# Two-layer transformer block with four mixed attention branches and an MLP

A Trainium2 kernel in raw Bass, and a series of changes to it. Each change is traced through the code, then its result is given.

`plan` describes the whole block as items with an engine, a cost, an order and needs, and `arrange` places them one at a time into a stream for each engine. The sync queue loads weight units into four `raw` slots, the scalar engine copies them to `w_hi`, the vector engine writes the remainder to `w_lo`, and PE multiplies them in chunks. Projection jobs alternate between the two halves of `ps_d`, guarded by `set_free`. Transposes, scores and attention products pass through the four banks of `ps_b`, guarded by `bank_full` and `bank_free`. Further counters such as `lo_split`, `unit_done` and `x_landed` order the loads, the splits and the readers.

## The inputs

The reference program's inputs, by name, type and shape:

~~~text
x: float32 [1, 256, 1024]
mem: float32 [1, 256, 1024]
positions: int32 [1, 256]
g_mix: float32 [2, 1024]
w_in: float32 [2, 1024, 10656]
b_gate: float32 [2, 4096]
a_qn: float32 [2, 64]
a_kn: float32 [2, 64]
a_sink: float32 [2, 8]
b_qa_norm: float32 [2, 384]
b_kva_norm: float32 [2, 256]
b_w_uq: float32 [2, 384, 768]
b_w_ukv: float32 [2, 256, 1024]
b_qn: float32 [2, 96]
b_kn: float32 [2, 96]
c_qn: float32 [2, 3, 64]
c_kn: float32 [2, 3, 64]
m_g_mem: float32 [2, 1024]
m_w_kv: float32 [2, 1024, 1024]
m_qn: float32 [2, 128]
m_kn: float32 [2, 128]
w_branch: float32 [2, 4, 512, 1024]
w_out: float32 [2, 1024, 1024]
g_mlp: float32 [2, 1024]
w_up: float32 [2, 1024, 4096]
w_down: float32 [2, 4096, 1024]
~~~

## The kernel

This version passes the check below. Parts that the changes do not touch are left out, as marked.

~~~python
from contextlib import ExitStack
import numpy as np
import concourse.bass as bass
from concourse import mybir
P = 128
F32 = mybir.dt.float32
F32R = mybir.dt.float32r
BF16 = mybir.dt.bfloat16
I32 = mybir.dt.int32
ALU = mybir.AluOpType
ACT = mybir.ActivationFunctionType
AX_X = mybir.AxisListType.X
D, S, DEPTH = 1024, 256, 2
TT = S // P
DC = D // P
HD, HR = 64, 32
A_H, A_KV = 8, 2
B_H, B_Q, B_C, B_R = 8, 384, 256, 32
B_W = HD + B_R
C_G, C_H = 3, 8
M_H, M_D = 4, 128
BW, FF = 512, 4 * D
DILATION = (1, 4, 16)
EPS, NEG, THETA = 1e-6, -1e30, 10000.0
COL = {"aq": 0, "akv": 512, "cq": 768, "ckv": 1152, "c": 1440, "mq": 1440 + 9 * 512, "gate": 1440 + 10 * 512}
N_IN = COL["gate"] + 4 * D
assert S == 2 * P and all(d == 1 or d * P >= S for d in DILATION)
UC, NW = 2, 512
RAW, RING = 4, 4
BANKS = 4
HEADS = "AMBC"
STATS, STAT_W, TOPS = 4, TT * A_H, 64
P_RING, PT_RING = {"C": 2, "": 4}, 2
UPS = FF // NW
GCOL = {"g_mix": 0, "g_mlp": DC, "m_g_mem": 2 * DC, "b_qa_norm": 3 * DC, "b_kva_norm": 3 * DC + 3,
        "m_qn": 3 * DC + 5, "m_kn": 3 * DC + 6, "b_qn": 3 * DC + 7, "b_kn": 3 * DC + 8}
GROW = {"aq": 0, "ak": HD, "bq": 8 * HD, "kr": 8 * HD + B_R}
GROW.update({"cq%d" % g: (2 + g) * HD for g in range(C_G)})
GROW.update({"ck%d" % g: (2 + C_G + g) * HD for g in range(C_G)})
GROW_W = 8 * HD + 2 * B_R
SCALE = {"A": HD ** -0.5, "B": B_W ** -0.5, "C": HD ** -0.5, "M": M_D ** -0.5}
MASK = {("A", 0): (0, P), ("A", 1): (P, S), ("B", 0): (0, P), ("B", 1): (P + S, S),
        ("C", 0): (P + 2 * S, C_G * P), ("C", 1): (P + 2 * S + C_G * P, C_G * S)}
MASK_W = P + 2 * S + C_G * (P + S)
STAT = {"h": ("h", 0), "y": ("r", 0), "lat": ("r", 0), "lat3": ("r", 3), "m": ("r", 0), "r0": ("r", 0), "r1": ("r", 4)}
LOADS = 7
ALL_LOADS = 9 * DEPTH - 1
FREQ = HD // 2 + B_R // 2
class Item:
    def __init__(self, kind, engine, cost, order, needs, a, since=0.0):
        self.since = since
        self.kind, self.engine, self.cost, self.order, self.needs, self.a = kind, engine, cost, order, needs, a
        self.opens, self.closed_by = 0, []
        self.banks, self.uses = [], []
        self.end = None
LOOK = {"PE": 0.1, "ACT": 0.25, "DVE": 0.25, "POOL": 0.0, "DMA": 0.0}
def arrange(items):
    hop = 0.15
    free = {"PE": 0.0, "ACT": 0.0, "DVE": 0.0, "POOL": 14.5, "DMA": 2.4}
    placed = {e: [] for e in free}
    missing, followers = {}, {}
    waiting = {e: [] for e in free}
    for it in items:
        missing[it] = len(it.needs)
        for before, _ in it.needs:
            followers.setdefault(before, []).append(it)
        if not it.needs:
            waiting[it.engine].append((it.since, it))
    bank_use, bank_closer = [0] * BANKS, [None] * BANKS
    left = len(items)
    def open_banks(n):
        ready = sorted((0.0 if bank_closer[b] is None else bank_closer[b].end + hop, b) for b in range(BANKS)
                       if bank_closer[b] is None or bank_closer[b].end is not None)
        return ready[:n] if len(ready) >= n else None
    while left:
        best = None
        for e, them in waiting.items():
            can = []
            for ready, it in them:
                begin = max(ready, free[e])
                if it.opens:
                    banks = open_banks(it.opens)
                    if banks is None:
                        continue
                    begin = max(begin, banks[-1][0])
                can.append(((begin, it.order), ready, it))
            pick = None
            if can:
                soon = min(c[0][0] for c in can) + LOOK[e]
                pick = min((c for c in can if c[0][0] <= soon), key=lambda c: (c[0][1], c[0][0]))
            if pick and (best is None or pick[0][0] < best[0][0]):
                best = pick
        (begin, _), ready, it = best
        waiting[it.engine].remove((ready, it))
        if it.opens:
            for k, (_, b) in enumerate(sorted(open_banks(it.opens), key=lambda r: r[1])):
                it.banks.append(b)
                it.uses.append(bank_use[b])
                bank_use[b] += 1
                bank_closer[b] = it.closed_by[k]
        it.end = begin + it.cost
        free[it.engine] = it.end
        placed[it.engine].append(it)
        left -= 1
        for after in followers.get(it, ()):
            missing[after] -= 1
            if not missing[after]:
                at = max(b.end + (lag if lag is not None else 0.0 if b.engine == after.engine else hop)
                         for b, lag in after.needs)
                at = max(at, after.since)
                waiting[after.engine].append((at, after))
    return placed
def act_cost(n, pointers=0):
    return 0.19 + n / 1200 + 0.09 * pointers
def dve_cost(n):
    return 0.155 + n / 960
def plan():
# ... lines 118 to 122 left out
    axis = [0.0]
    def item(kind, engine, cost, needs, order=None, chain=None, since=0.0, **a):
        it = Item(kind, engine, cost, axis[0] if order is None else order,
                  [b if isinstance(b, tuple) else (b, None) for b in needs if b is not None], a, since)
        chain = kind if chain is None else chain
        if chain:
            if chain in last_of:
                it.needs.append((last_of[chain], None))
            last_of[chain] = it
        items.append(it)
        return it
    def count(what):
        n[what] += 1
        return n[what] - 1
# ... lines 137 to 140 left out
    class Job:
        pass
    def new_job(w, cn):
        job = Job()
        job.j, job.w, job.cn, job.last, job.taken = len(jobs), w, cn, None, None
        jobs.append(job)
        return job
    def unit(w, row, kn, col, cn, l, stat, chunk, first, last, job=None, up=None, sides=((0, 1),)):
        u = len(units)
        units.append(dict(w=w, l=l, row=row, kn=kn, col=col, cn=cn))
        ahead = axis[0] - 9.0
        load = item("load", "DMA", kn * cn * 512 / 300e3,
                    [unit_chunks[u - RAW]["lo"] if u >= RAW else None], order=ahead, u=u)
        hi = item("hi", "ACT", act_cost(kn * cn), [(load, 2.0), unit_chunks[u - RING]["chunks"][-1] if u >= RING else None],
                  order=ahead, u=u)
        lo = item("lo", "DVE", dve_cost(kn * cn), [hi], order=ahead, u=u)
        own = []
        name, c0 = STAT[stat]
        for i, tts in [(i, tts) for tts in sides for i in range(kn)]:
            c = c0 + chunk + i
            begins, ends = first and i == 0, last and i == kn - 1
            needs = [lo, stat_last[name, c][0]]
            if begins and job is not None and job.j >= 2:
# ... lines 164 to 174 left out
    def again(count_, job):
        for own in unit_chunks[-count_:]:
            for it in list(own["chunks"]):
                a = dict(it.a, n=count("chunk"), tts=(1,))
                other = item("chunk", "PE", it.cost, [own["lo"]], **a)
                stat_last[a["name"], a["c"]][2].append(other)
                own["chunks"].append(other)
                job.last = other
    def pieces(w, rows, col, cn, l, stat, row0=0, chunk0=0, part=None, job=None, fine=False):
        kc = rows // P
        job = new_job(w, cn) if job is None else job
        for k in [0] + list(range(1, UC)) * fine + list(range(UC, kc, UC)):
            if part is None or part[0] <= k < part[1]:
                kn = 1 if fine and k < UC else min(UC, kc - k)
                unit(w, row0 + k * P, kn, col, cn, l, stat, chunk0 + k, k == 0, k + kn == kc, job=job)
        return job
    def norm(job, segs, factor, home=None, **k):
        q, tok = count("norm"), count("tok")
        if home is None:
            home = n["ring"] = (n["ring"] + 1) % 2
        homes[tok] = home
        free = tok_turns.get(home_last.get(home), [])
        home_last[home] = tok
        wide = sum(g["n"] * g["d"] for g in segs) * TT
        rope = k.get("rope") or ("kr" if k.get("keyrope") else None)
        kept = dict(q=q, job=job, segs=segs, tok=tok, rope=rope, joinkey=k.get("joinkey"))
        take = item("take", "ACT", act_cost(wide) + (0.2 if rope == "aq" else 0), [job.last, k.get("copied")] + free, free=free,
                    copied=k.get("copied"), **kept)
        job.taken = take
        sqr = item("square", "ACT", act_cost(wide), [take] + held["sq"], src="D", **kept)
        after_pow = norms[q - STATS]["pow"] if q >= STATS else None
        after_use = norms[q - STATS]["use"] if q >= STATS else None
        cost = sum(dve_cost(g["n"] * g["d"] * TT) + 0.25 for g in segs)
        sm = item("sums", "DVE", cost, [sqr, after_pow, after_use, eps_at.get(factor)], src="D", factor=factor, **kept)
        held["sq"] = [sm]
        w = sum(g["n"] for g in segs) * TT
        pw = item("pow", "POOL", 0.4 + 0.16 * w, [sm], q=q, w=w, src="D", factor=factor)
        tab = None
        if rope:
            rw = B_R if rope in ("bq", "kr") else HD
            i = count("table")
            tab = item("table", "POOL", 0.8, [tables_ready, rotates[i - 2] if i >= 2 else None, (unit_chunks[-1]["load"], 3.0)],
                       i=i, rope=rope, rw=rw, l=k["l"], before=rotates[i - 2] if i >= 2 else None)
        scaled = count("scale")
        sc = item("scale", "DVE", sum(dve_cost(g["n"] * g["d"] * TT) for g in segs), [pw], scaled=scaled, **kept)
        norms.append(dict(pow=pw, use=sc))
        done = sc
        scaled_at[tok] = scaled
        if rope or k.get("joinkey"):
            seg = segs[-1]
            wide = TT * seg["n"] * seg["d"]
            cost = 2 * dve_cost(wide) + 2 * dve_cost(wide // 2) + 0.2 if rope else 0.3
            ready = count("ready")
            done = item("rotate", "DVE", cost, [sc, tab, key_at.get("kr") if k.get("joinkey") else None],
                        table=tab, ready=ready, key=key_at.get("ready"), scaled=scaled, **kept)
            if rope:
                rotates.append(done)
            if k.get("keyrope"):
                key_at["kr"], key_at["ready"] = done, ready
                done = sc
            else:
                tok_ready_at[tok] = ready
        tok_ready_of[tok] = (done, job)
        tok_turns[tok] = []
        return tok
    homes, home_last, scaled_at = {}, {}, {}
    norms, rotates, key_at, eps_at = [], [], {}, {}
    def turn(source, came, c, m, width, dest, mode="plain", gain=None, l=0, order=None, since=0.0, **k):
        blocks = m * TT
        needs = list(came)
        if mode == "split":
            name, c0 = STAT[dest]
            for i in range(m):
                needs += stat_last.get((name, c0 + c + i), (None, None, []))[2]
        else:
            needs += plain_last.get(dest, [])
        t = item("turn", "PE", 0.06 + 0.108 * blocks, needs, order=order, chain="", since=since, source=source, c=c, m=m, width=width, l=l, **k)
        t.opens = 1
        if mode == "split" and gain not in (None, "half"):
            cost = m * act_cost(S, 1)
        else:
            cost = act_cost(m * S, 1 if gain else 0)
        lay = tok_turns.get(home_last.pop(dest, None), []) if dest in home_last else []
        if lay:
            left_homes[dest] = lay
        lay = left_homes.get(dest, []) if c == 0 else []
        soon = (axis[0] if order is None else order) - 3.0
        e = item("evict", "ACT", cost, [t] + lay, order=soon, chain="", lay=lay, of=t, dest=dest, mode=mode, gain=gain, c=c, m=m, width=width, l=l)
        out = e
        if mode == "split":
            out = item("evict_lo", "DVE", m * dve_cost(S) if gain not in (None, "half") else dve_cost(m * S), [e], order=soon,
                       chain="", of=t, hi=e, dest=dest, gain=gain, c=c, m=m, l=l)
            for i in range(m):
                stat_last[name, c0 + c + i] = (out, t, [])
        else:
            plain_turns.setdefault(dest, []).append((out, t))
        t.closed_by = [out]
        if source[0] == "tok":
            tok_turns[source[1]].append(t)
        return out
    left_homes = {}
    def turns(tok, count_, width, dest, mode="plain", gain=None, l=0, order=None):
        plain_turns[dest] = []
        for c in range(0, count_, 2):
            done, job = tok_ready_of[tok]
            turn(("tok", tok), [done], c, min(2, count_ - c), width, dest, mode, gain, l, order=order, home=homes[tok],
                 ready=tok_ready_at.get(tok), scaled=scaled_at.get(tok))
    def row_norm(source, l, factor, came, tt, **k):
        q = count("norm")
        sqr = item("square", "ACT", act_cost(D) + 0.2, list(came) + held["sq"] + [norms[q - STATS]["pow"] if q >= STATS else None],
                   since=8.0, q=q, src=source, tt=tt, l=l, **k)
        sm = item("sums", "DVE", 0.5, [sqr], q=q, src=source, tt=tt, factor=factor)
        held["sq"] = [sm]
        pw = item("pow", "POOL", 0.56, [sm], q=q, w=1, src=source, tt=tt, factor=factor)
        norms.append(dict(pow=pw, use=sm))
        eps_at[factor] = sm
        factor_at[factor] = pw
    factor_at = {}
    def copy_values(job, dest, factor, takes):
        v = count("v")
        it = item("copyv", "ACT", 1.3 if factor else 0.6, [job.last, factor_at.get(factor)], job=job, dest=dest, factor=factor, v=v,
                  takes=takes, root=factor_at.get(factor))
        values_at[dest] = it
        if takes:
            job.taken = it
        return it
# ... lines 301 to 375 left out
    def heads_of(l, branch, heads):
        if branch == "A":
            together = [(h, h + A_H // A_KV) for h in range(A_H // A_KV)]
        elif branch == "C":
            together = [(h, h + 1) for h in range(0, heads, 2)]
        else:
            together = [(h,) for h in range(heads)]
        return [(l, branch, hs, tt, heads) for tt in range(TT) for hs in together]
    def spread(todo, start, end):
        here = axis[0]
        for i, a in enumerate(todo):
            axis[0] = start + (end - start) * i / len(todo)
            head_steps(*a)
        axis[0] = here
    angles = item("angles", "DVE", 2.6, [], order=9.0, since=9.0, shift=0)
    angles = item("angles", "DVE", 2.3, [angles], order=12.0, since=11.0, shift=1)
    sines = item("sines", "ACT", 0.6, [angles], order=12.0)
    tables_ready = item("tables", "DVE", 1.0, [sines], order=12.0)
    masks = item("masks", "DVE", 2.0, [], order=25.0, since=25.0)
    selects = item("selects", "POOL", 5.0, [masks], order=25.0)
    half = DC // 2
    for l in range(DEPTH):
        def x_turns(c0, c1, dest, gain, came, jobs_needed, order=None):
            for c in range(c0, c1, 2):
                turn(("x", jobs_needed), came, c, 2, P, dest, "split", gain, l, order=order,
                     since=0.0 if jobs_needed else (5.0, 5.6, 8.4)[min(c // 2, 2)])
        if l == 0:
            x_turns(0, half, "h", "g_mix", [], ())
            x_turns(half, DC, "h", "g_mix", [], (), order=5.0)
        for tt in range(TT):
            row_norm("x", l, "mix", held["x"], tt, jobs=held["xjobs"])
        for tt in range(TT):
            ld = item("loadmem", "ACT", 0.4, [steps[-1]["pv"] if l else None], since=9.0, tt=tt, pv=steps[-1]["pv"] if l else None)
            row_norm("mem", l, "mem", [(ld, 4.0)], tt)
            held["mem%d" % tt] = ld
        plain = [(held["mem%d" % tt], 4.0) for tt in range(TT)]
        def w_in(col, cn, part=None, job=None, fine=False):
            return pieces("w_in", D, col, cn, l, "h", part=part, job=job, fine=fine)
        aq = w_in(COL["aq"], BW, part=(0, half), fine=l == 0)
        v0 = w_in(COL["c"] + 2 * BW, BW, part=(0, half))
        aq = w_in(COL["aq"], BW, part=(half, DC), job=aq)
        turns(norm(aq, [dict(col=0, n=A_H, d=HD)], "mix", rope="aq", l=l), A_H // 2, 2 * HD, "qA")
        v0 = w_in(COL["c"] + 2 * BW, BW, part=(half, DC), job=v0)
        copy_values(v0, "vC0", "mix", True)
        j = w_in(COL["c"] + 5 * BW, BW)
        copy_values(j, "vC1", "mix", True)
        j = w_in(COL["akv"], 2 * A_KV * HD)
        cp = copy_values(j, "vA", "mix", False)
        turns(norm(j, [dict(col=0, n=A_KV, d=HD)], "mix", rope="ak", copied=cp, l=l), 1, P, "kA")
        for c in range(0, DC, 2):
            turn(("mem", None), plain, c, 2, P, "m", "split", "m_g_mem", l, order=axis[0] - 8.0 + 1.4 * c)
        a_from = axis[0] + 8.0
        j = pieces("m_w_kv", D, 0, BW, l, "m")
        turns(norm(j, [dict(col=0, n=M_H, d=M_D)], "mem", l=l), M_H, M_D, "kM", gain="m_kn", l=l)
        j = pieces("m_w_kv", D, BW, BW, l, "m")
        copy_values(j, "vM", "mem", True)
        j = w_in(COL["cq"], B_Q)
        turns(norm(j, [dict(col=0, n=1, d=B_Q)], "mix", l=l), B_Q // P, P, "lat", "split", "b_qa_norm", l)
        j = w_in(COL["ckv"], B_C + B_R)
        turns(norm(j, [dict(col=0, n=1, d=B_C), dict(col=B_C, n=1, d=B_R)], "mix", keyrope=True, l=l),
              B_C // P, P, "lat3", "split", "b_kva_norm", l)
        j = w_in(COL["mq"], BW)
        turns(norm(j, [dict(col=0, n=M_H, d=M_D)], "mix", l=l), M_H, M_D, "qM", gain="m_qn", l=l)
        m_from = axis[0]
        for i in range(2):
            j = pieces("b_w_uq", B_Q, i * 384, 384, l, "lat")
            turns(norm(j, [dict(col=0, n=4, d=HD, st=B_W), dict(col=HD, n=4, d=B_R, st=B_W)], None, rope="bq", l=l,
                       home="qC%d" % (1 + i)),
                  4, B_W, "qB%d" % i, gain="b_qn", l=l)
        j = w_in(COL["c"] + 8 * BW, BW)
        copy_values(j, "vC2", "mix", True)
        for i in range(2):
            j = pieces("b_w_ukv", B_C, i * 512, 512, l, "lat", chunk0=3)
            cp = copy_values(j, "vB%d" % i, None, False)
            turns(norm(j, [dict(col=0, n=4, d=HD, st=2 * HD)], None, joinkey=True, copied=cp, l=l, home="kC%d" % (1 + i)), 4, B_W, "kB%d" % i,
                  gain="b_kn", l=l)
# ... lines 452 to 498 left out
        for part in ((0, half), (half, DC)):
            for cg in range(2):
                if part[0] == 0:
                    outs.append(new_job("w_out", BW))
                pieces("w_out", D, cg * BW, BW, l, "y", part=part, job=outs[cg])
        half_jobs = []
        came = []
        for cg in range(2):
            rs = item("residual", "DVE", 1.25, [outs[cg].last], job=outs[cg], cg=cg, tts=(0, 2), after=outs[cg].last)
            outs[cg].taken = rs
            half_jobs.append(outs[cg])
            came.append(rs)
            x_turns(cg * half, (cg + 1) * half, "h", "g_mlp", list(came), tuple(half_jobs), order=axis[0] - (2.0 if cg else 8.0))
        axis[0] += 4.0
        for tt in range(TT):
            row_norm("x", l, "mlp", came, tt, jobs=tuple(half_jobs))
        axis[0] -= 4.0
        down = [new_job("w_down", BW) for _ in range(2)]
        def down_units(f, cg):
            if l + 1 == DEPTH and f == UPS - 1 and cg:
                for k in range(0, NW // P, UC):
                    unit("w_down", f * NW + k * P, UC, cg * BW, BW, l, "r%d" % (f % 2), k, False, k + UC == NW // P, job=down[cg],
                         sides=((0,),))
                down[cg].sides = [down[cg].last]
                again(2, down[cg])
                return
            for k in range(0, NW // P, UC):
                unit("w_down", f * NW + k * P, UC, cg * BW, BW, l, "r%d" % (f % 2), k, f == 0 and k == 0,
                     f == UPS - 1 and k + UC == NW // P, job=down[cg])
        for f in range(UPS):
# ... lines 529 to 537 left out
                          root=factor_at["mlp"]) for tt in range(TT)]
            up.opener.closed_by = relus
            ready = count("ready")
            held["sq"] = []
            sqv = item("relusq", "ACT", 1.06, relus + free, up=up, home=home, free=free, ready=ready)
            tok_ready_of[tok], tok_ready_at[tok] = (sqv, None), ready
            if f:
                for cg in range(2):
                    down_units(f - 1, cg)
            turns(tok, NW // P, P, "r%d" % (f % 2), "split", order=axis[0] - 8.0 if f == UPS - 1 else None)
        held["x"], held["xjobs"] = [], ()
        came, half_jobs = [], []
        for cg in range(2):
            down_units(UPS - 1, cg)
            if l + 1 == DEPTH and cg:
                item("residual", "DVE", 0.7, [down[cg].sides[0]], job=down[cg], cg=cg, tts=(0, 1), after=down[cg].sides[0])
                item("residual", "DVE", 0.7, [down[cg].last], job=down[cg], cg=cg, tts=(1, 2), after=down[cg].last)
                continue
            rs = item("residual", "DVE", 1.25, [down[cg].last], job=down[cg], cg=cg, order=axis[0] - 3.0, tts=(0, 2), after=down[cg].last)
            down[cg].taken = rs
            came.append(rs)
# ... lines 559 to 567 left out
def hybrid_block(nc, x, mem, positions, inv_freq, g_mix, w_in, b_gate, a_qn, a_kn, a_sink, b_qa_norm, b_kva_norm,
# ... lines 569 to 598 left out
    with ExitStack() as ctx:
        def sb(name, shape, dt=F32):
            return ctx.enter_context(nc.sbuf_tensor(name, shape, dt))
        def sem(name):
            return ctx.enter_context(nc.semaphore(name))
# ... lines 604 to 615 left out
        prob, probT = sb("prob", [P, P_RING[""], S]), sb("probT", [P, PT_RING, S])
        kr = sb("kr", [P, TT, B_R])
        g_row = sb("g_row", [P, GROW_W])
        g_all = sb("g_all", [P, DEPTH, 3 * DC + 9])
        sink = sb("sink", [P, A_H])
        cos2, sin2 = sb("cos2", [P, TT, HD]), sb("sin2", [P, TT, HD])
        cosr, sinr = sb("cosr", [P, TT, B_R]), sb("sinr", [P, TT, B_R])
        g_cos, g_sin = sb("g_cos", [P, 2, TT, HD]), sb("g_sin", [P, 2, TT, HD])
        mask = sb("mask", [P, MASK_W], BF16)
        no_mask, nothing = sb("no_mask", [P, 1]), sb("nothing", [P, 1])
        ident = sb("ident", [P, P])
        sums, root = sb("sums", [P, STATS, STAT_W]), sb("root", [P, STATS, STAT_W])
        power = sb("power", [P, STAT_W])
        eps_f = {n: sb("eps_" + n, [P, TT]) for n in ("mix", "mlp", "mem")}
        neg_top, part_top = sb("neg_top", [P, TOPS]), sb("part_top", [P, 2, C_G])
        neg_sink = sb("neg_sink", [P, A_H])
        factor = {n: sb("factor_" + n, [P, TT]) for n in ("mix", "mlp", "mem")}
        den, den_sink = sb("den", [P, 2, A_H]), sb("den_sink", [P, 2, A_H])
        rden = sb("rden", [P, A_H])
        at = [0]
        def part(n):
            at[0] += n
            return early[:, (at[0] - n) * S:at[0] * S]
# ... lines 639 to 667 left out
        ps_d = ctx.enter_context(nc.psum_tensor("ps_d", [P, 2, TT, NW], F32))
        ps_b = ctx.enter_context(nc.psum_tensor("ps_b", [P, BANKS, NW], F32))
# ... lines 670 to 695 left out
        def set_value(job):
            return job.j // 2 + 1
        def turned(eng, t):
            eng.wait_ge(bank_full[t.banks[0]], t.a["full"][0])
        def emptied(eng, t):
            eng.wait_ge(bank_free[t.banks[0]], t.a["freed"][0])
        def home_of(home):
            place = tok[:, home] if home in (0, 1) else (q_c if home[0] == "q" else k_c)[:, int(home[2])].rearrange("p c s -> p (c s)")
            return place.rearrange("p (t c) -> p t c", t=TT)
        def gain_of(a, c, wd=P):
            return g_all[0:wd, a["l"], GCOL[a["gain"]] + c:GCOL[a["gain"]] + c + 1]
        def top_of(st):
            return neg_top[:, st["top"]:st["top"] + 1]
        def prob_of(st):
            return exps[st["branch"]][0][:, st["slot"]]
        def row_gains(l):
            return [(g_row[:, GROW[n]:GROW[n] + g.shape[-1]], g) for n, g in
                    (("aq", a_qn[l:l + 1, :]), ("ak", a_kn[l:l + 1, :]),
                     ("cq0", c_qn.rearrange("l g d -> l (g d)")[l:l + 1, :]),
                     ("ck0", c_kn.rearrange("l g d -> l (g d)")[l:l + 1, :]),
                     ("bq", b_qn[l:l + 1, HD:B_W]), ("kr", b_kn[l:l + 1, HD:B_W]))] + [(sink[:], a_sink[l:l + 1, :])]
        x_rows = x.rearrange("b (t p) d -> p (b t) d", p=P)
        @block.sync
        def _(sp):
            at_u = {}
            for u, w in enumerate(units):
                if u >= RAW:
                    sp.wait_ge(lo_split, u - RAW + 1)
                l, r0 = w["l"], w["l"] * rows[w["w"]] + w["row"]
                src = flat[w["w"]][r0:r0 + w["kn"] * P, w["col"]:w["col"] + w["cn"]]
                sp.dma_start(raw[:, u % RAW, 0:w["kn"], 0:w["cn"]], src.rearrange("(k p) n -> p k n", p=P))\
                    .then_inc(raw_landed[u % RAW], 16)
                if u == 2:
                    sp.dma_start(xs[:, :, NW:D], x_rows[:, :, NW:D]).then_inc(x_landed[2], 16)
                if u == 3:
                    sp.dma_start(pos_in.bitcast(I32), positions.rearrange("b (t p) -> p (b t)", p=P),
                                 allow_slow_non_contiguous=True).then_inc(freq_landed, 16)
                    sp.dma_start(inv_in, inv_freq.broadcast_to([P, FREQ])).then_inc(freq_landed, 16)
                if l == 0 and u >= RAW or l and units[u - 1]["l"] < l:
                    at_u[l] = min(at_u.get(l, u), u)
                if l in at_u:
                    if l and u == at_u[l]:
                        sp.wait_ge(gain_table, count["table"] // DEPTH * l)
                    for dst, src in row_gains(l)[2 * (u - at_u[l]):2 * (u - at_u[l]) + 2]:
                        sp.dma_start(dst, src.broadcast_to([P, src.shape[1]]), allow_slow_non_contiguous=True).then_inc(gains_landed, 16)
            to = out.rearrange("b (t p) d -> p (b t) d", p=P)
            first, second = jobs[-2], jobs[-1]
            sp.wait_ge(set_free[first.j % 2], set_value(first))
            sp.dma_start(to[:, :, 0:NW], xs[:, :, 0:NW]).then_inc(stored, 16)
            sp.wait_ge(half_added, 1)
            sp.dma_start(to[:, 0, NW:D], xs[:, 0, NW:D]).then_inc(stored, 16)
            sp.wait_ge(set_free[second.j % 2], set_value(second))
            sp.dma_start(to[:, 1, NW:D], xs[:, 1, NW:D]).then_inc(stored, 16)
            sp.wait_ge(stored, 48)
        @block.gpsimd
        def _(pool):
            nc.gpsimd.memset(no_mask[:], 0.0).then_inc(seeded, 1)
            nc.gpsimd.memset(ident[:], 0.0).then_inc(pool_chain, 1)
            nc.gpsimd.memset(power[:], -0.5)
            nc.gpsimd.memset(g_all[:, :, GCOL["b_qn"]:], 1.0).then_inc(pool_chain, 1)
# ... lines 756 to 767 left out
            for dst, src in loads:
                pool.dma_start(dst, src, allow_slow_non_contiguous=True).then_inc(g_all_landed, 16)
            assert len(loads) == ALL_LOADS
            for it in placed["POOL"]:
# ... lines 772 to 777 left out
                elif it.kind == "table":
# ... lines 779 to 785 left out
                    nc.gpsimd.tensor_tensor(g_cos[:, i % 2, :, 0:rw], c_t[:], gain, ALU.mult)
                    nc.gpsimd.tensor_tensor(g_sin[:, i % 2, :, 0:rw], s_t[:], gain, ALU.mult).then_inc(gain_table, 1)
                elif it.kind == "selects":
                    pool.wait_ge(dve_const, 1)
# ... lines 790 to 804 left out
                        last.then_inc(pool_chain, 1)
                        pool.wait_ge(pool_chain, 3 + second)
        @block.scalar
        def _(act):
            act.dma_start(xs[:, :, 0:2 * P], x_rows[:, :, 0:2 * P]).then_inc(x_landed[0], 16)
            act.dma_start(g_all[:, 0, 0:DC], g_mix[0].rearrange("(c p) -> p c", p=P),
                          allow_slow_non_contiguous=True).then_inc(g_mix_landed, 16)
            act.dma_start(xs[:, :, 2 * P:NW], x_rows[:, :, 2 * P:NW]).then_inc(x_landed[1], 16)
            act.wait_ge(seeded, 1)
            nc.scalar.activation(nothing[:], no_mask[:], ACT.Sin)
            gained = mixed_in = False
            for it in placed["ACT"]:
                a = it.a
                if it.kind == "hi":
                    u = a["u"]
                    kn, cn = units[u]["kn"], units[u]["cn"]
                    act.wait_ge(raw_landed[u % RAW], 16 * (u // RAW + 1))
                    if u >= RING:
                        act.wait_ge(unit_done, unit_chunks[u - RING]["chunks"][-1].a["n"] + 1)
                    nc.scalar.activation(w_hi[:, u % RING, 0:kn, 0:cn], raw[:, u % RAW, 0:kn, 0:cn],
                                         ACT.Copy).then_inc(hi_split, 1)
                elif it.kind == "sines":
                    act.wait_ge(angle_ready, 2)
                    nc.scalar.activation(trig, trig, ACT.Sin).then_inc(trig_ready, 1)
                elif it.kind == "square":
                    slot, src = a["q"] % STATS, a["src"]
                    if a["q"]:
                        act.wait_ge(squares_summed, a["q"])
                    if src == "D":
# ... lines 834 to 839 left out
                        else:
# ... lines 841 to 844 left out
                            of = tile[:, :, 0:w]
                        nc.scalar.activation(to, of, ACT.Square).then_inc(squares, 1)
                    else:
                        if a["q"] >= STATS:
                            act.wait_ge(root_ready, a["q"] - STATS + 1)
                        if src == "x":
                            for c in range(3):
                                act.wait_ge(x_landed[c], 16)
                            for job in a["jobs"]:
                                act.wait_ge(set_free[job.j % 2], set_value(job))
                            of = xs[:, a["tt"]]
                        else:
                            act.wait_ge(mem_landed[a["tt"]], 16 * (a["l"] + 1))
                            of = mem_in[:, a["tt"]]
                        nc.scalar.activation(sq[:], of, ACT.Square, accum_out=sums[:, slot, 0:1]).then_inc(squares, 1)
                elif it.kind == "take":
                    job, seg, tile = a["job"], a["segs"][0], home_of(homes[a["tok"]])
# ... lines 862 to 873 left out
                    else:
                        w = job.cn if seg.get("st") else max(g["col"] + g["n"] * g["d"] for g in a["segs"])
                        last = nc.scalar.activation(tile[:, :, 0:w], ps_d[:, job.j % 2, :, 0:w], ACT.Copy)
                    last.then_inc(set_free[job.j % 2], 1)
                elif it.kind == "evict":
                    t, m, c, wd = a["of"], a["m"], a["c"], a["width"]
                    b = t.banks[0]
                    act.wait_ge(bank_full[b], t.a["full"][0])
                    if (a["gain"] not in (None, "half", "g_mix") or a["gain"] == "g_mix" and a["l"]) and not gained:
                        act.wait_ge(g_all_landed, 16 * ALL_LOADS)
                        gained = True
                    if a["gain"] == "g_mix" and not mixed_in:
                        act.wait_ge(g_mix_landed, 16)
                        mixed_in = True
                    src = ps_b[0:wd, b, 0:m * S].rearrange("p (c s) -> p c s", s=S)
                    for lay in a["lay"]:
                        turned(act, lay)
                    if a["mode"] == "plain":
                        scale = SCALE["A"] if a["dest"][:2] in ("qA", "qC") else 1.0
                        if a["gain"]:
                            scale = gain_of(a, 0, wd)
                        nc.scalar.activation(plain[a["dest"]][0:wd, c:c + m], src, ACT.Copy, scale=scale).then_inc(bank_free[b], 1)
                    else:
                        name, c0 = STAT[a["dest"]]
# ... lines 898 to 912 left out
                elif it.kind == "copyv":
# ... lines 914 to 924 left out
                    for tt in range(TT):
                        last = nc.scalar.activation(values[dest][:, tt], of[:, tt], ACT.Copy, scale=factor[a["factor"]][:, tt:tt + 1])
                    last.then_inc(v_ready if dest == "vA" else set_free[j % 2], 1)
                elif it.kind == "loadmem":
                    if a["pv"] is not None:
# ... lines 930 to 963 left out
                elif it.kind == "relusq":
                    for b, freed_to in zip(a["up"].opener.banks, a["up"].opener.a["freed"]):
                        act.wait_ge(bank_free[b], freed_to)
                    for t in a["free"]:
                        turned(act, t)
                    nc.scalar.activation(tok[:, a["home"]], sq[:], ACT.Square).then_inc(tok_ready, 1)
                else:
                    assert False, it.kind
        @block.vector
        def _(dve):
            chain = [0]
            def link(ins):
                chain[0] += 1
                ins.then_inc(dve_chain, 1)
                dve.wait_ge(dve_chain, chain[0])
            gained = False
            for it in placed["DVE"]:
                a = it.a
                if it.kind == "lo":
# ... lines 983 to 985 left out
                    nc.vector.tensor_tensor(w_lo[:, u % RING, 0:kn, 0:cn], raw[:, u % RAW, 0:kn, 0:cn],
                                            w_hi[:, u % RING, 0:kn, 0:cn].bitcast(F32), ALU.subtract).then_inc(lo_split, 1)
                elif it.kind == "angles":
                    shift = a["shift"]
# ... lines 990 to 1008 left out
                    nc.vector.tensor_scalar(r, r, float(np.float32(3.1415925)), -float(np.float32(3.1415925)),
                                            ALU.min, ALU.max).then_inc(angle_ready, 1)
                    dve.wait_ge(angle_ready, shift + 1)
                elif it.kind == "tables":
# ... lines 1013 to 1115 left out
                elif it.kind == "evict_lo":
# ... lines 1117 to 1125 left out
                    else:
# ... lines 1127 to 1129 left out
                        elif a["gain"] == "g_mix" and not a["l"]:
                            dve.wait_ge(g_mix_landed, 16)
                        for i in range(m):
                            last = nc.vector.scalar_tensor_tensor(out=lo[:, i], in0=src_t[:, i], scalar=gain_of(a, c + i),
# ... lines 1134 to 1209 left out
                elif it.kind == "residual":
                    job, cg, (t0, t1) = a["job"], a["cg"], a["tts"]
                    dve.wait_ge(unit_done, a["after"].a["n"] + 1)
                    xc = xs[:, t0:t1, cg * NW:(cg + 1) * NW]
                    nc.vector.tensor_tensor(xc, ps_d[:, job.j % 2, t0:t1], xc, ALU.add)\
                        .then_inc(half_added if t1 == 1 else set_free[job.j % 2], 1)
                else:
                    assert False, it.kind
        @block.tensor
        def _(pe):
            def idle_turns(n):
                for _ in range(n):
                    nc.tensor.transpose(ps_d[:, 1, 0, 0:P], ident[:], ident[:])
            pe.wait_ge(ident_ready, 1)
            idle_turns(24)
            for it in placed["PE"]:
                a = it.a
                if it is placed["PE"][2]:
                    idle_turns(16)
                for b, closes, count_freed in a["prior"]:
                    if closes is not None and closes.kind == "mask":
                        pe.wait_ge(masked, closes.a["e"] + 1)
                    elif closes is not None:
                        pe.wait_ge(bank_free[b], count_freed)
                if it.kind == "chunk":
                    job, up = a["job"], a["up"]
                    if a["first"] and job is not None and job.j >= 2:
                        pe.wait_ge(set_free[job.j % 2], set_value(job) - 1)
                    emptied(pe, a["turn"])
                    if a["i"] == 0 or 1 not in a["tts"]:
                        pe.wait_ge(lo_split, a["u"] + 1)
                    hi, lo = stat[a["name"]]
                    wh, wl = (w[:, a["u"] % RING, a["i"], 0:a["cn"]] for w in (w_hi, w_lo))
# ... lines 1243 to 1249 left out
                elif it.kind == "turn":
                    (src, i), b, m, wd = a["source"], it.banks[0], a["m"], a["width"]
                    if src == "tok":
                        if a["ready"] is not None:
                            pe.wait_ge(tok_ready, a["ready"] + 1)
                        else:
                            pe.wait_ge(scaled, a["scaled"] + 1)
                    elif src == "x":
                        if not i:
                            pe.wait_ge(x_landed[min(a["c"] // 2, 2)], 16)
                        for job in i:
                            pe.wait_ge(set_free[job.j % 2], set_value(job))
                    elif src == "mem":
                        for tt in range(TT):
                            pe.wait_ge(mem_landed[tt], 16 * (a["l"] + 1))
                    elif src == "o":
                        for on in a["from_groups"]:
                            emptied(pe, on.a["group"]["opener"])
                    elif src == "Y":
                        pe.wait_ge(y_added, a["mixed"].a["added"])
                    for k in range(m * TT):
                        c, tt = a["c"] + k // TT, k % TT
# ... lines 1272 to 1281 left out
                elif it.kind == "scores":
# ... lines 1283 to 1285 left out
                    for st, b in zip(a["sts"], it.banks):
# ... lines 1287 to 1295 left out
                        else:
                            r0 = h % 2 * HD
                            q, k = q_c[r0:r0 + HD, g, h // 2, qs], k_c[r0:r0 + HD, g, h // 2, 0:keys]
                        nc.tensor.matmul(ps_b[:, b, 0:keys], q, k, start=True, stop=True).then_inc(bank_full[b], 1)
                elif it.kind == "pturn":
                    st, b = a["st"], it.banks[0]
                    pe.wait_ge(prob_ready, st["s"] + 1)
                    for k in range(a["m"]):
                        c = a["c"] + k
                        last = nc.tensor.transpose(ps_b[:, b, k * P:(k + 1) * P], prob_of(st)[:, c * P:(c + 1) * P], ident[:])
                    last.then_inc(bank_full[b], 1)
                elif it.kind == "pv":
# ... lines 1308 to 1311 left out
                    if a["first"]:
                        for v in a["values"]:
                            if v.a["takes"]:
                                pe.wait_ge(set_free[v.a["job"].j % 2], set_value(v.a["job"]))
                    for v in a["values"]:
                        if not v.a["takes"] and h % 4 == 0:
                            pe.wait_ge(v_ready, v.a["shared"])
                    d = M_D if branch == "M" else HD
                    vs = {"A": [v_a], "B": [v_b], "M": [v_m], "C": [v_c[:, g] for g in range(C_G)]}[branch]
# ... lines 1321 to 1330 left out
_INS = ["x", "mem", "positions", "inv_freq", "g_mix", "w_in", "b_gate", "a_qn", "a_kn", "a_sink", "b_qa_norm",
        "b_kva_norm", "b_w_uq", "b_w_ukv", "b_qn", "b_kn", "c_qn", "c_kn", "m_g_mem", "m_w_kv", "m_qn", "m_kn",
        "w_branch", "w_out", "g_mlp", "w_up", "w_down"]
def kernel(**inputs):
# ... lines 1335 to 1340 left out
    for name in _INS:
        a = np.ascontiguousarray(inputs[name])
        arrays[f"in_{name}_dram"] = a
        args.append(nc.dram_tensor(f"in_{name}_dram", a.shape, mybir.dt.from_np(a.dtype), kind="ExternalInput").ap())
    out = nc.dram_tensor("out_0_dram", (1, S, D), F32, kind="ExternalOutput").ap()
# ... lines 1346 to 1349 left out
~~~

## The check

Each version is built for the chip and then run in the instruction-level simulator with its race detector on. The run must end, and the outputs must be finite and agree with the reference within bounds. A version can fail by a data race (a PSUM bank conflict among them), a semaphore race, a deadlock, NaN or inf, wrong values, a read of memory that it has not written, or a refusal by the build. The simulator fills memory that was never written with NaN and refuses most reads of bytes that still belong to an earlier tile.

## Change 1, to the kernel above

~~~diff
--- before.py
+++ after.py
@@ -56,7 +56,7 @@
 LOOK = {"PE": 0.1, "ACT": 0.25, "DVE": 0.25, "POOL": 0.0, "DMA": 0.0}
 def arrange(items):
     hop = 0.15
-    free = {"PE": 0.0, "ACT": 0.0, "DVE": 0.0, "POOL": 14.5, "DMA": 2.4}
+    free = {"PE": 0.0, "ACT": 0.0, "DVE": 0.0, "POOL": 14.5, "DMA": 4.0}
     placed = {e: [] for e in free}
     missing, followers = {}, {}
     waiting = {e: [] for e in free}
@@ -149,7 +149,7 @@
         u = len(units)
         units.append(dict(w=w, l=l, row=row, kn=kn, col=col, cn=cn))
         ahead = axis[0] - 9.0
-        load = item("load", "DMA", kn * cn * 512 / 300e3,
+        load = item("load", "DMA", kn * cn * 512 / 190e3,
                     [unit_chunks[u - RAW]["lo"] if u >= RAW else None], order=ahead, u=u)
         hi = item("hi", "ACT", act_cost(kn * cn), [(load, 2.0), unit_chunks[u - RING]["chunks"][-1] if u >= RING else None],
                   order=ahead, u=u)
~~~

The change delays the planner's assumed start of the weight loads from 2.4 to 4.0 and lowers their assumed rate, so `arrange` may order every engine's work differently. Two things are to be checked: whether the `bank_full` and `bank_free` counts waited on match the bank uses of the new order, and whether the engine streams in `placed` can all run to their end without a cycle of waits.

In `arrange` an item that opens banks records them with `it.banks.append(b)` and `it.uses.append(bank_use[b])`, and `bank_closer[b] = it.closed_by[k]` names the item that empties each. `open_banks` offers only a bank, of the four, whose closer is None or already has an `end`. The printed waits carry no number of the old order: an evict takes `b = t.banks[0]` and `t.a["full"][0]` from its turn, and PE takes bank and count from `a["prior"]`. Each bank's uses run opener, closer, next opener, and the counts travel with the items.

The two edited numbers say when a load is assumed to start and how long it lasts. They enter neither `needs` nor the test for an `end`. An item becomes a candidate only when `missing[after]` is zero. Loads are chained by kind, and the sync queue emits them in `units` order. A planned need always names an item placed earlier, and everything ahead on the same queue was also placed earlier. The sync queue's extra wait on `gain_table` stands at the first unit of layer 1, behind MLP units that depend on the attention which the layer 0 tables feed. The placement order is thus an order in which all streams finish.

Verdict: it passes the check.

Result: the version passed the check.

## Change 2, to the kernel above

~~~diff
--- before.py
+++ after.py
@@ -393,15 +393,13 @@
     tables_ready = item("tables", "DVE", 1.0, [sines], order=12.0)
     masks = item("masks", "DVE", 2.0, [], order=25.0, since=25.0)
     selects = item("selects", "POOL", 5.0, [masks], order=25.0)
-    half = DC // 2
     for l in range(DEPTH):
         def x_turns(c0, c1, dest, gain, came, jobs_needed, order=None):
             for c in range(c0, c1, 2):
                 turn(("x", jobs_needed), came, c, 2, P, dest, "split", gain, l, order=order,
                      since=0.0 if jobs_needed else (5.0, 5.6, 8.4)[min(c // 2, 2)])
         if l == 0:
-            x_turns(0, half, "h", "g_mix", [], ())
-            x_turns(half, DC, "h", "g_mix", [], (), order=5.0)
+            x_turns(0, DC, "h", "g_mix", [], ())
         for tt in range(TT):
             row_norm("x", l, "mix", held["x"], tt, jobs=held["xjobs"])
         for tt in range(TT):
@@ -411,6 +409,7 @@
         plain = [(held["mem%d" % tt], 4.0) for tt in range(TT)]
         def w_in(col, cn, part=None, job=None, fine=False):
             return pieces("w_in", D, col, cn, l, "h", part=part, job=job, fine=fine)
+        half = DC // 2
         aq = w_in(COL["aq"], BW, part=(0, half), fine=l == 0)
         v0 = w_in(COL["c"] + 2 * BW, BW, part=(0, half))
         aq = w_in(COL["aq"], BW, part=(half, DC), job=aq)
~~~

The change merges the first layer's two `x_turns` calls into one, drops the second call's `order=5.0`, and moves `half` into the layer loop. Two things are to be checked: whether the `idle_turns(16)` writes to `ps_d[:, 1, 0, 0:P]`, tied to `placed["PE"][2]`, still precede every chunk of that set, and whether each turn's `x_landed` wait can be met in the new order.

Jobs are numbered as they are made: `aq` is 0 and `v0` is 1, so `v0` is the first job in `ps_d[:, 1]`. Chunks are chained in creation order. The first half of `aq` makes units with kn of 1, 1 and 2, hence four chunks ahead of any chunk of `v0`, whose index in `placed["PE"]` is therefore at least 4 however the turns are ordered. `idle_turns(16)` is emitted before index 2. The TensorE page of the Trainium skill states that matmuls start and complete in program order, so these unused transposes land before that set's first chunk.

The turns have c of 0, 2, 4 and 6, and `min(a["c"] // 2, 2)` gives entries 0, 1, 2 and 2. Those entries cover columns 0:256, 256:512 and 512:1024. The scalar queue issues the first two loads before its first wait. The sync queue issues the third at `u == 2`, while its `lo_split` waits start at u = 4. None of these three loads depends on a PE item, so all four waits are met in any order. `half` is assigned before `part=(0, half)` first uses it.

Verdict: it passes the check.

Result: the version passed the check.

## Change 3, on top of change 2

~~~diff
--- before.py
+++ after.py
@@ -416,13 +416,11 @@
         turns(norm(aq, [dict(col=0, n=A_H, d=HD)], "mix", rope="aq", l=l), A_H // 2, 2 * HD, "qA")
         v0 = w_in(COL["c"] + 2 * BW, BW, part=(half, DC), job=v0)
         copy_values(v0, "vC0", "mix", True)
-        j = w_in(COL["c"] + 5 * BW, BW)
-        copy_values(j, "vC1", "mix", True)
         j = w_in(COL["akv"], 2 * A_KV * HD)
         cp = copy_values(j, "vA", "mix", False)
         turns(norm(j, [dict(col=0, n=A_KV, d=HD)], "mix", rope="ak", copied=cp, l=l), 1, P, "kA")
         for c in range(0, DC, 2):
-            turn(("mem", None), plain, c, 2, P, "m", "split", "m_g_mem", l, order=axis[0] - 8.0 + 1.4 * c)
+            turn(("mem", None), plain, c, 2, P, "m", "split", "m_g_mem", l, order=axis[0] - 16.0 + 1.4 * c)
         a_from = axis[0] + 8.0
         j = pieces("m_w_kv", D, 0, BW, l, "m")
         turns(norm(j, [dict(col=0, n=M_H, d=M_D)], "mem", l=l), M_H, M_D, "kM", gain="m_kn", l=l)
@@ -436,6 +434,8 @@
         j = w_in(COL["mq"], BW)
         turns(norm(j, [dict(col=0, n=M_H, d=M_D)], "mix", l=l), M_H, M_D, "qM", gain="m_qn", l=l)
         m_from = axis[0]
+        j = w_in(COL["c"] + 5 * BW, BW)
+        copy_values(j, "vC1", "mix", True)
         for i in range(2):
             j = pieces("b_w_uq", B_Q, i * 384, 384, l, "lat")
             turns(norm(j, [dict(col=0, n=4, d=HD, st=B_W), dict(col=HD, n=4, d=B_R, st=B_W)], None, rope="bq", l=l,
@@ -507,11 +507,9 @@
             outs[cg].taken = rs
             half_jobs.append(outs[cg])
             came.append(rs)
-            x_turns(cg * half, (cg + 1) * half, "h", "g_mlp", list(came), tuple(half_jobs), order=axis[0] - (2.0 if cg else 8.0))
-        axis[0] += 4.0
+            x_turns(cg * half, (cg + 1) * half, "h", "g_mlp", list(came), tuple(half_jobs))
         for tt in range(TT):
             row_norm("x", l, "mlp", came, tt, jobs=tuple(half_jobs))
-        axis[0] -= 4.0
         down = [new_job("w_down", BW) for _ in range(2)]
         def down_units(f, cg):
             if l + 1 == DEPTH and f == UPS - 1 and cg:
@@ -543,7 +541,7 @@
             if f:
                 for cg in range(2):
                     down_units(f - 1, cg)
-            turns(tok, NW // P, P, "r%d" % (f % 2), "split", order=axis[0] - 8.0 if f == UPS - 1 else None)
+            turns(tok, NW // P, P, "r%d" % (f % 2), "split")
         held["x"], held["xjobs"] = [], ()
         came, half_jobs = [], []
         for cg in range(2):
~~~

The change plans the `vC1` projection after `mq`, moves the `mem` turns earlier, and removes the special orders around the MLP turns and norms. Two things are to be checked: whether `set_free` and `set_value` still guard each half of `ps_d` under the renumbered jobs, and whether the earlier `m` evictions into the shared `r` columns wait for all earlier readers of those columns.

`new_job` numbers jobs by creation. In the first layer `aq` and `v0` stay 0 and 1, `akv` becomes 2, the two `m_w_kv` jobs 3 and 4, `cq` 5, `ckv` 6, `mq` 7 and `vC1` 8; the first `b_w_uq` job keeps 9. Parity and value both come from `job.j`. A first chunk waits for `set_value(job) - 1`, so job 8 waits for 4 on `set_free[0]`, the releases of jobs 0, 2, 4 and 6, and job 9 waits for 4 on `set_free[1]`, those of 1, 3, 5 and 7. Each half is released by its own previous user before it is overwritten.

`STAT` puts `m` at columns 0 to 7 of `r`, shared with `y`, `r0`, `r1`, `lat` and `lat3`. A split `turn` adds the third entry of `stat_last` for each of its columns to `needs`; `again` shows reading chunks being appended there. `order` never enters `needs`. The readers thus stand ahead of the turn on PE, whose matmuls complete in program order by the TensorE page of the Trainium skill. The evict waits on that turn's `bank_full`, so it writes after those reads.

Verdict: it passes the check.

Result: the version passed the check.

## Change 4, on top of change 2

~~~diff
--- before.py
+++ after.py
@@ -258,11 +258,10 @@
         if lay:
             left_homes[dest] = lay
         lay = left_homes.get(dest, []) if c == 0 else []
-        soon = (axis[0] if order is None else order) - 3.0
-        e = item("evict", "ACT", cost, [t] + lay, order=soon, chain="", lay=lay, of=t, dest=dest, mode=mode, gain=gain, c=c, m=m, width=width, l=l)
+        e = item("evict", "ACT", cost, [t] + lay, order=order, chain="", lay=lay, of=t, dest=dest, mode=mode, gain=gain, c=c, m=m, width=width, l=l)
         out = e
         if mode == "split":
-            out = item("evict_lo", "DVE", m * dve_cost(S) if gain not in (None, "half") else dve_cost(m * S), [e], order=soon,
+            out = item("evict_lo", "DVE", m * dve_cost(S) if gain not in (None, "half") else dve_cost(m * S), [e], order=order,
                        chain="", of=t, hi=e, dest=dest, gain=gain, c=c, m=m, l=l)
             for i in range(m):
                 stat_last[name, c0 + c + i] = (out, t, [])
@@ -416,13 +415,11 @@
         turns(norm(aq, [dict(col=0, n=A_H, d=HD)], "mix", rope="aq", l=l), A_H // 2, 2 * HD, "qA")
         v0 = w_in(COL["c"] + 2 * BW, BW, part=(half, DC), job=v0)
         copy_values(v0, "vC0", "mix", True)
-        j = w_in(COL["c"] + 5 * BW, BW)
-        copy_values(j, "vC1", "mix", True)
         j = w_in(COL["akv"], 2 * A_KV * HD)
         cp = copy_values(j, "vA", "mix", False)
         turns(norm(j, [dict(col=0, n=A_KV, d=HD)], "mix", rope="ak", copied=cp, l=l), 1, P, "kA")
         for c in range(0, DC, 2):
-            turn(("mem", None), plain, c, 2, P, "m", "split", "m_g_mem", l, order=axis[0] - 8.0 + 1.4 * c)
+            turn(("mem", None), plain, c, 2, P, "m", "split", "m_g_mem", l)
         a_from = axis[0] + 8.0
         j = pieces("m_w_kv", D, 0, BW, l, "m")
         turns(norm(j, [dict(col=0, n=M_H, d=M_D)], "mem", l=l), M_H, M_D, "kM", gain="m_kn", l=l)
@@ -436,6 +433,8 @@
         j = w_in(COL["mq"], BW)
         turns(norm(j, [dict(col=0, n=M_H, d=M_D)], "mix", l=l), M_H, M_D, "qM", gain="m_qn", l=l)
         m_from = axis[0]
+        j = w_in(COL["c"] + 5 * BW, BW)
+        copy_values(j, "vC1", "mix", True)
         for i in range(2):
             j = pieces("b_w_uq", B_Q, i * 384, 384, l, "lat")
             turns(norm(j, [dict(col=0, n=4, d=HD, st=B_W), dict(col=HD, n=4, d=B_R, st=B_W)], None, rope="bq", l=l,
~~~

The change gives evictions their turn's own order, lets the `mem` turns take the default order, and plans the `vC1` projection after `mq`. Two things are to be checked: whether each bank in `ps_b` is emptied and counted in `bank_free` before its next opener without a circular wait, and whether `set_free` still guards `ps_d` with the jobs renumbered around `vC1`.

Each turn sets `t.opens = 1` and `t.closed_by = [out]`, where `out` is the evict, or `evict_lo` in split mode. The evict needs the turn and its `lay` turns, and `evict_lo` needs the evict. `open_banks` withholds a bank until its closer has an `end`, and PE waits on `bank_free[b]` for the count in `a["prior"]`, or on `masked` where the closer is a mask item. Passing `order=order` leaves the default `axis[0]` when it is None, and `soon` had no other use. Order only ranks candidates whose needs are placed, so a closer always precedes the next opener in placement. Waits and queue positions all point to earlier placements, which leaves no circle.

In the first layer, moving the `vC1` projection makes `akv` job 2, `m_w_kv` jobs 3 and 4, `cq` 5, `ckv` 6, `mq` 7 and `vC1` 8, with that layer's jobs from 9 on unmoved. The first chunk of `vC1` waits for `set_value(job) - 1`, that is 4 on `set_free[0]`, after jobs 0, 2, 4 and 6. Its copy makes the count 5, which is what job 10's first chunk waits for. The halves of `ps_d` stay guarded.

Verdict: it passes the check.

Result: the version passed the check.

## Change 5, on top of change 2

~~~diff
--- before.py
+++ after.py
@@ -258,7 +258,7 @@
         if lay:
             left_homes[dest] = lay
         lay = left_homes.get(dest, []) if c == 0 else []
-        soon = (axis[0] if order is None else order) - 3.0
+        soon = (axis[0] if order is None else order) - 6.0
         e = item("evict", "ACT", cost, [t] + lay, order=soon, chain="", lay=lay, of=t, dest=dest, mode=mode, gain=gain, c=c, m=m, width=width, l=l)
         out = e
         if mode == "split":
@@ -416,13 +416,11 @@
         turns(norm(aq, [dict(col=0, n=A_H, d=HD)], "mix", rope="aq", l=l), A_H // 2, 2 * HD, "qA")
         v0 = w_in(COL["c"] + 2 * BW, BW, part=(half, DC), job=v0)
         copy_values(v0, "vC0", "mix", True)
-        j = w_in(COL["c"] + 5 * BW, BW)
-        copy_values(j, "vC1", "mix", True)
         j = w_in(COL["akv"], 2 * A_KV * HD)
         cp = copy_values(j, "vA", "mix", False)
         turns(norm(j, [dict(col=0, n=A_KV, d=HD)], "mix", rope="ak", copied=cp, l=l), 1, P, "kA")
         for c in range(0, DC, 2):
-            turn(("mem", None), plain, c, 2, P, "m", "split", "m_g_mem", l, order=axis[0] - 8.0 + 1.4 * c)
+            turn(("mem", None), plain, c, 2, P, "m", "split", "m_g_mem", l, order=axis[0] - 12.0 + 1.4 * c)
         a_from = axis[0] + 8.0
         j = pieces("m_w_kv", D, 0, BW, l, "m")
         turns(norm(j, [dict(col=0, n=M_H, d=M_D)], "mem", l=l), M_H, M_D, "kM", gain="m_kn", l=l)
@@ -436,6 +434,8 @@
         j = w_in(COL["mq"], BW)
         turns(norm(j, [dict(col=0, n=M_H, d=M_D)], "mix", l=l), M_H, M_D, "qM", gain="m_qn", l=l)
         m_from = axis[0]
+        j = w_in(COL["c"] + 5 * BW, BW)
+        copy_values(j, "vC1", "mix", True)
         for i in range(2):
             j = pieces("b_w_uq", B_Q, i * 384, 384, l, "lat")
             turns(norm(j, [dict(col=0, n=4, d=HD, st=B_W), dict(col=HD, n=4, d=B_R, st=B_W)], None, rope="bq", l=l,
~~~

The change orders evictions 6.0 instead of 3.0 ahead of their turns, moves the `mem` turns earlier, and plans the `vC1` projection after `mq`. Two things are to be checked: whether every `vC1` reader in `pv` waits for the `set_free` value of the renumbered job, and whether evictions pulled forward on the scalar queue leave no cycle between `bank_full` and `bank_free` waits.

In the first layer the even jobs up to `vC1` are now `aq` 0, `akv` 2, the second `m_w_kv` 4, `ckv` 6 and `vC1` 8. Each raises `set_free[0]` once: a take by its `last.then_inc`, a copy by `set_free[j % 2]`, while the `vA` copy raises `v_ready` instead. The first chunk of `vC1` waits for 4, so its copy is the fifth increment. A first `pv` waits for `set_value(v.a["job"])`, which is 8 // 2 + 1 = 5. Parity and value are computed from the job held in the value item, so the reader follows the renumbering.

The evict has `needs` of `[t] + lay`, and its order of 6.0 ahead is only a rank in `pick`. It joins `waiting` when `missing` is zero, which requires its turn to be placed. A turn is placed only into a bank whose closer is None or has an `end`. The scalar queue therefore never holds an evict ahead of work that its turn's bank depends on. `bank_full` and `bank_free` waits both point back in placement order, for the `mem` turns at `axis[0] - 12.0 + 1.4 * c` too.

Verdict: it passes the check.

Result: the version passed the check.

## Change 6, on top of change 4

~~~diff
--- before.py
+++ after.py
@@ -620,7 +620,7 @@
         cosr, sinr = sb("cosr", [P, TT, B_R]), sb("sinr", [P, TT, B_R])
         g_cos, g_sin = sb("g_cos", [P, 2, TT, HD]), sb("g_sin", [P, 2, TT, HD])
         mask = sb("mask", [P, MASK_W], BF16)
-        no_mask, nothing = sb("no_mask", [P, 1]), sb("nothing", [P, 1])
+        no_mask = sb("no_mask", [P, 1])
         ident = sb("ident", [P, P])
         sums, root = sb("sums", [P, STATS, STAT_W]), sb("root", [P, STATS, STAT_W])
         power = sb("power", [P, STAT_W])
@@ -809,7 +809,7 @@
                           allow_slow_non_contiguous=True).then_inc(g_mix_landed, 16)
             act.dma_start(xs[:, :, 2 * P:NW], x_rows[:, :, 2 * P:NW]).then_inc(x_landed[1], 16)
             act.wait_ge(seeded, 1)
-            nc.scalar.activation(nothing[:], no_mask[:], ACT.Sin)
+            nc.scalar.activation(sq[:, 0:1], no_mask[:], ACT.Sin)
             gained = mixed_in = False
             for it in placed["ACT"]:
                 a = it.a
~~~

The change removes the `nothing` buffer and lets the first `ACT.Sin` activation write its unused result into `sq[:, 0:1]`. Two things are to be checked: whether that write, which raises no semaphore, is ordered against the next write of `sq`, and whether no engine reads or otherwise uses those bytes of `sq` before real data replaces the result.

`nc.scalar.activation(sq[:, 0:1], no_mask[:], ACT.Sin)` stands before the loop over `placed["ACT"]` and carries no `then_inc`. Squares are chained by kind, so the first one is the row norm of `x` with q = 0. It writes all of `sq[:]`, column 0 included. Its guard `if a["q"]:` is false, `a["q"] >= STATS` is false, and it then waits for the three `x_landed` entries, which the loads of `xs` raise. None of these counts says that the sine activation has finished.

Two scalar instructions thus write the first element of each partition of `sq` with only their place on one queue between them, and that place is no wait for the earlier one to finish: the ScalarE page of the Trainium skill states that back-to-back ACTIVATEs overlap. The race detector meets an unordered write after write at that Square, in the buffer `sq`.

The second place adds nothing: no printed line reads the sine value, and `relusq`, which does read `sq[:]`, belongs to the MLP after it has been refilled. The value is wanted by nobody, yet the write itself is a use of shared bytes that has to be ordered.

Verdict: it fails with a data race.

Result: the version failed with a data race.

~~~text
RaceCondition: Single-core race (core 0)
WRITE(sq) without proper synchronization with prior op WRITE(sq) which is Activation instruction #4, but this WRITE is only synchronized with Activation instructions through #0.
Prior Instruction I-1102 : ACT Activation wait:S[seeded]>=1 out=[dt.float32@sq_set:[[1024, 128], [1, 1]]] in=[dt.float32@no_mask_set:[[1, 128], [1, 1]], 0, 1, 0] func=ActivationFunctionType.Sin 
Current Instruction I-1121 : ACT Activation wait:S[x_landed2]>=16 out=[dt.float32@sq_set:[[1024, 128], [1, 1024]], dt.float32@sums_set:[[64, 128], [1, 1]]] in=[dt.float32@xs_set:[[2048, 128], [1, 1024]], 0, 1, 0] func=ActivationFunctionType.Square  update:S[squares]++1
~~~

## Change 7, on top of change 5

~~~diff
--- before.py
+++ after.py
@@ -420,7 +420,7 @@
         cp = copy_values(j, "vA", "mix", False)
         turns(norm(j, [dict(col=0, n=A_KV, d=HD)], "mix", rope="ak", copied=cp, l=l), 1, P, "kA")
         for c in range(0, DC, 2):
-            turn(("mem", None), plain, c, 2, P, "m", "split", "m_g_mem", l, order=axis[0] - 12.0 + 1.4 * c)
+            turn(("mem", None), plain, c, 2, P, "m", "split", "m_g_mem", l)
         a_from = axis[0] + 8.0
         j = pieces("m_w_kv", D, 0, BW, l, "m")
         turns(norm(j, [dict(col=0, n=M_H, d=M_D)], "mem", l=l), M_H, M_D, "kM", gain="m_kn", l=l)
@@ -881,9 +881,6 @@
                     if (a["gain"] not in (None, "half", "g_mix") or a["gain"] == "g_mix" and a["l"]) and not gained:
                         act.wait_ge(g_all_landed, 16 * ALL_LOADS)
                         gained = True
-                    if a["gain"] == "g_mix" and not mixed_in:
-                        act.wait_ge(g_mix_landed, 16)
-                        mixed_in = True
                     src = ps_b[0:wd, b, 0:m * S].rearrange("p (c s) -> p c s", s=S)
                     for lay in a["lay"]:
                         turned(act, lay)
@@ -1216,15 +1213,9 @@
                     assert False, it.kind
         @block.tensor
         def _(pe):
-            def idle_turns(n):
-                for _ in range(n):
-                    nc.tensor.transpose(ps_d[:, 1, 0, 0:P], ident[:], ident[:])
             pe.wait_ge(ident_ready, 1)
-            idle_turns(24)
             for it in placed["PE"]:
                 a = it.a
-                if it is placed["PE"][2]:
-                    idle_turns(16)
                 for b, closes, count_freed in a["prior"]:
                     if closes is not None and closes.kind == "mask":
                         pe.wait_ge(masked, closes.a["e"] + 1)
@@ -1255,7 +1246,7 @@
                             pe.wait_ge(scaled, a["scaled"] + 1)
                     elif src == "x":
                         if not i:
-                            pe.wait_ge(x_landed[min(a["c"] // 2, 2)], 16)
+                            pe.wait_ge(x_landed[2 * a["c"] // DC], 16)
                         for job in i:
                             pe.wait_ge(set_free[job.j % 2], set_value(job))
                     elif src == "mem":
~~~

The change gives the `mem` turns the default order, removes the scalar engine's `g_mix_landed` wait and the `idle_turns` transposes, and computes the `x_landed` index as `2 * a["c"] // DC`. Two things are to be checked: whether the `x_landed` entry each turn waits for covers the `xs` columns it reads, and whether `g_mix` has landed in `g_all` before scalar evictions read it.

DC is 8, so `2 * a["c"] // DC` gives 0, 0, 1 and 1 for c of 0, 2, 4 and 6. `x_landed[0]` is raised by the load of `xs` columns 0:256, `x_landed[1]` by 256:512 and `x_landed[2]` by 512:1024. The turn at c = 2 transposes chunks 2 and 3, columns 256:512, yet waits only for `x_landed[0]`. The turns at 4 and 6 likewise wait for entry 1 and read what entry 2 covers. On PE the c = 2 turn follows c = 0 with its wait already met, so its first transpose reads `xs` at column 256 with no wait on that load: a data race.

The second place is also faulty. `g_mix` reaches `g_all` by a load that raises `g_mix_landed`, and the scalar branch's remaining gain wait, on `g_all_landed`, skips `g_mix` in layer 0. The vector engine's own wait does not hold the scalar engine back. That race comes later: the first eviction must wait for `bank_full` from the c = 0 turn, while PE proceeds directly to c = 2.

Verdict: it fails with a data race.

Result: the version failed with a data race.

~~~text
RaceCondition: Single-core race (core 0)
READ(xs) without proper synchronization with prior op WRITE(xs) that updates x_landed1 to 16, but this READ only waited on x_landed1 >= 0. The prior op is SDMA packets on HWDGE queue of Activation (qActDynamicHW) engines 0,1,2,3,4,5,6,7,8,9,10,11,12,13,14,15 (#2 on engine 0).
Prior Instruction I-1100 : ACT DMACopy out=[dt.float32@xs_set+256:[[2048, 128], [1024, 2], [1, 256]]] in=[dt.float32@in_x_dram_set+256:[[1024, 128], [131072, 2], [1, 256]]] queue=qActDynamicHW mode=Copy oob_is_err=True cce_op=AluOpType.bypass single_packet=False ant_dge_precooked=True  update:S[x_landed1]+=16
[cut]
~~~
